# A change to a kernel

A Trainium2 kernel in raw Bass. Each change is traced through the code before it is run; then its result is given, and at the end why.

## The inputs

From the reference program:

~~~python
D_MODEL = 2048
BATCH = 1
SEQ = 256
DEPTH = 1
RET_HEADS = 8
RET_QK_DIM = 128
RET_V_DIM = 256
RET_QK_WIDTH = RET_HEADS * RET_QK_DIM
RET_V_WIDTH = RET_HEADS * RET_V_DIM
RET_CHUNK = 128
ROPE_BASE = 10000.0
S5_GROUP = 16
S5_WIDTH = D_MODEL // 2
S5_GROUPS = S5_WIDTH // S5_GROUP
S5_STATE = 64
DT_MIN = 1e-3
DT_MAX = 1e-1
D_FF = -(-8 * D_MODEL // (3 * 256)) * 256
NORM_EPS = 1e-6
GN_EPS = 1e-5
IN_SIZES = (RET_QK_WIDTH, RET_QK_WIDTH, RET_V_WIDTH, RET_V_WIDTH, S5_WIDTH, D_MODEL, D_MODEL)
IN_WIDTH = sum(IN_SIZES)
IN_SPLITS = tuple(int(s) for s in np.cumsum(IN_SIZES)[:-1])
BRANCH_WIDTH = D_MODEL // 2
N_BRANCH = 3
ATTN_HEAD_DIM = 128
ATTN_HEADS = BRANCH_WIDTH // ATTN_HEAD_DIM
ATTN_WIDTH = ATTN_HEADS * ATTN_HEAD_DIM
MOBA_BLOCK = 256
MOBA_TOPK = 3
QUERY_CHUNK = 64
GLA_HEADS = 4
GLA_VAL_DIM = BRANCH_WIDTH // GLA_HEADS
GLA_KEY_DIM = GLA_VAL_DIM // 2
GLA_KEY_WIDTH = GLA_HEADS * GLA_KEY_DIM
GLA_VAL_WIDTH = GLA_HEADS * GLA_VAL_DIM
CONV_K = 3
def setup_inputs(seed=0):
    out = dict(first_inputs(seed))
    for name, value in second_inputs(seed + 1).items():
        if name != "x":
            out[name + "_2"] = value
    return out
def setup_inputs(seed=0):
    import zlib
    import numpy as np
    out = dict(_drawn_inputs(seed))
    spreads = {}
    factors = {'ssm_a_re': 64.0,
     'norm1_w_2': 3.236,
     'gla_b_2': 8.0,
     'gla_norm_w_2': 40.344,
     'norm2_w_2': 16.528,
     'final_norm_w_2': 8.537}
    for name, (base, spread) in spreads.items():
        noise = np.random.default_rng([zlib.crc32(name.encode()), seed]).standard_normal(out[name].shape)
        drawn = base * np.exp(spread * noise) if base else spread * noise
        out[name] = __import__('jax').numpy.asarray(drawn.astype(out[name].dtype))
    for name, factor in factors.items():
        out[name] = (out[name] * factor).astype(out[name].dtype)
    return out
~~~

## The kernel

This version passes the check below. Parts that the changes do not touch are left out, as marked.

~~~python
from contextlib import ExitStack
import concourse.bass as bass
from concourse import mybir
F32 = mybir.dt.float32
F32R = mybir.dt.float32r
I32 = mybir.dt.int32
ALU = mybir.AluOpType
ACT = mybir.ActivationFunctionType
AX_X = mybir.AxisListType.X
P = 128
T = 256
D = 2048
# ... lines 13 to 35 left out
class Phase:
    def __init__(self, iters, blocks, outs, summed=False, beside=1):
        self.iters, self.blocks, self.outs, self.summed, self.beside = iters, blocks, outs, summed, beside
        self.opens = False
        self.tiles = [n for kind, n in blocks if kind == W]
        self.asides = len(blocks) - len(self.tiles)
        assert len(self.tiles) % SLOTS == 0 and outs % 2 == 0
        self.offsets = [sum(n for _, n in blocks[:j]) * P * P for j in range(len(blocks))]
        self.words = sum(n for _, n in blocks) * P * P
    def uses(self, g, m):
        return g * (len(self.tiles) // SLOTS) + (self.first_block // SLOTS + m // SLOTS + 1)
    def weight_count(self, g, m):
        return g * len(self.tiles) + (self.first_weight + m + 1)
    def out_count(self, g, o):
        return g * self.outs + (self.first_out + o + 1)
# ... lines 51 to 55 left out
    def tiles_of(self, m):
        return self.tiles[m] if m < len(self.tiles) else KT
def schedule():
    w = (W, KT)
    a = (ADA, KT)
    ph = {
        "ada": Phase(8, [w] * 4, 0, summed=True),
        "u": Phase(2, [w] * 4 + [a] * 2, 4, beside=2),
        "heads": Phase(4, [w, w, w, a, w, w, a, w, w, w, a, w, w, a, w, w, a], 12),
        "ret": Phase(4, [w] * 8, 8),
        "glu": Phase(4, [w, w, a] * 4, 12, beside=2),
# ... lines 67 to 80 left out
        ph[name].opens = True
    block = weight = out = 0
    aside = [0, 0]
    for p in ph.values():
        p.first_block, p.first_weight, p.first_out, p.first_aside = block, weight, out, list(aside)
# ... lines 86 to 91 left out
def one(n):
    return bass.ds(n, 1)
class Own:
    def __init__(self, eng, sem):
        self.eng, self.sem, self.base, self.per, self.g, self.k, self.shift = eng, sem, 0, 0, 0, 0, 0
# ... lines 97 to 103 left out
    def mark(self, ins):
        ins.then_inc(self.sem, 1)
        self.k += 1
        return self.g * self.per + (self.base + self.k - self.shift)
    def step(self, ins):
        self.eng.wait_ge(self.sem, self.mark(ins))
# ... lines 110 to 113 left out
def program(nc, dram, out):
    ph = schedule()
    with ExitStack() as ctx:
        def sb(stack, name, shape, dt=F32):
            return stack.enter_context(nc.sbuf_tensor(name, shape, dt))
        def sem(name):
            return ctx.enter_context(nc.semaphore(name))
        raw, hi, lo = [], [], []
        for s in range(SLOTS):
            with ExitStack() as shared:
                raw.append(sb(shared, f"ring_raw{s}", [P, KT, P]))
            lo.append(sb(ctx, f"ring_lo{s}", [P, KT, P], F32R))
            hi.append(sb(ctx, f"ring_hi{s}", [P, KT, P], F32R))
# ... lines 127 to 133 left out
        gain = sb(ctx, "gain", [P, 4, KT])
# ... lines 135 to 253 left out
                    go_rstd = sb(early, "go_rstd", [P, T])
                    att_q = [sb(early, f"att_q{i}", [P, T]) for i in range(2)]
                    att_k = [sb(early, f"att_k{i}", [P, T]) for i in range(2)]
                    att_v = [sb(early, f"att_v{i}", [P, T]) for i in range(2)]
                with ExitStack() as late:
                    mixed = sb(late, "mixed_split", [P, KT, 2 * T], F32R)
                    with ExitStack() as conv:
                        cb = sb(conv, "conv_b", [P, T])
                        cc = sb(conv, "conv_c", [P, T])
                        cu = sb(conv, "conv_u", [P, T])
                        cp = sb(conv, "conv_p", [P, T + 2])
                        cy = sb(conv, "conv_y", [P, T])
                    mg = [sb(late, f"mg{i}", [P, T]) for i in range(2)]
                    br = [sb(late, f"br{i}", [P, T]) for i in range(3)]
                    y_out = sb(late, "y_out", [P, T])
            with ExitStack() as ffn:
                f2 = sb(ffn, "ffn2_split", [P, FF, 2 * T], F32R)
                f2_a = [sb(ffn, f"ffn2_a{i}", [P, T]) for i in range(2)]
                f2_b = [sb(ffn, f"ffn2_b{i}", [P, T]) for i in range(2)]
                f2_t = [sb(ffn, f"ffn2_t{i}", [P, T]) for i in range(2)]
                y_down = sb(ffn, "y_down", [P, T])
        def bank(name):
            return ctx.enter_context(nc.psum_tensor(name, [P, 2 * T], F32))
        acc = [bank("acc0"), bank("acc1")]
        p_turn, p_score, p_o, p_norm, p_z, p_y = (bank(n) for n in ("p_turn", "p_score", "p_o", "p_norm", "p_z", "p_y"))
# ... lines 279 to 284 stand in the diff
        c_tanh, c_done = sem("c_tanh"), sem("c_done")
        sq_done, sums_done, std_done = sem("sq_done"), sem("sums_done"), sem("std_done")
        sq_used = sem("sq_used")
        n_done, n_hi, h_done = sem("n_done"), sem("n_hi"), sem("h_done")
        dve_own, act_own, pool_own = sem("dve_own"), sem("act_own"), sem("pool_own")
        s5_trig, s5_params = sem("s5_trig"), sem("s5_params")
        s5_b_in = [sem(f"s5_b_in{i}") for i in range(2)]
        s5_c_in = [sem(f"s5_c_in{i}") for i in range(2)]
        z_done, x_half, x_ready = sem("z_done"), sem("x_half"), sem("x_ready")
        scan_core, scan_done, y_part = sem("scan_core"), sem("scan_done"), sem("y_part")
        s5_y_done, s5_sq, s5_in, s5_tanh, s5_m, s5_hi, s5_done = (
            sem(n) for n in ("s5_y_done", "s5_sq", "s5_in", "s5_tanh", "s5_m", "s5_hi", "s5_done"))
        R = {n: sem("ret_" + n) for n in ("rope", "decay", "turned", "scored", "v_n", "masked", "summed", "o", "mean",
                                          "dev", "sq", "var", "std", "tanh", "out", "hi", "done")}
        A = {n: sem("att_" + n) for n in ("turned", "scored", "v_n", "max", "exp", "p", "p_turned", "p_t", "summed",
                                          "hi", "done")}
        B = {n: sem("gla_" + n) for n in ("qk", "turned", "scored", "v_n", "intra", "kv", "s1", "states", "summed", "o",
                                          "var", "std", "tanh", "out", "hi", "done")}
        B0 = {n: sem("gate_" + n) for n in ("hi", "lo", "down", "half", "ad", "z", "zb", "abs", "ln", "log", "cum", "decays", "norm", "zero")}
        gr_tanh, gs_tanh, gb_tanh, mm_done, mm_hi, mm_split = (
            sem(n) for n in ("gr_tanh", "gs_tanh", "gb_tanh", "mm_done", "mm_hi", "mm_split"))
        m_done = sem("m_done")
        f_tanh, f_done, f_hi, f_split = sem("f_tanh"), sem("f_done"), sem("f_hi"), sem("f_split")
        cv_done, cv_hi, cv_split = sem("cv_done"), sem("cv_hi"), sem("cv_split")
        t0_done, mt_done, mx_done, mx_hi, mx_split = (sem(n) for n in ("t0_done", "mt_done", "mx_done", "mx_hi", "mx_split"))
        y_done = sem("y_done")
        out_ready, out_sent = sem("out_ready"), sem("out_sent")
        aside_in, aside_free = [[sem(f"aside_{n}{k}") for k in range(2)] for n in ("in", "free")]
        aside = {"u": [aside_y, aside_r], "heads": [aside_y], "glu": [aside_u, aside_s], "out1": [aside_u, aside_s], "ffa": aside_f}
        BY_POOL = {"glu": (0, 1), "out1": (1,), "ffa": (1,)}
        aside_mul, mod_done = [sem("aside_mul0"), sem("aside_mul1")], sem("mod_done")
        aside_after = {"glu": (s5_done, HALF), "ffa": (y_done, KT)}
        BY_PE = (0, 2, 4)
        block = ctx.enter_context(nc.Block())
        def opening(g):
            return isinstance(g, int) and g == 0
        def bodies(eng, p, first=0, last=0):
            for g in range(first):
                yield g
            if p.iters - last == first + 1:
                yield first
            elif p.iters - last > first:
                with eng.Fori(first, p.iters - last) as g:
                    yield g
            for g in range(p.iters - last, p.iters):
                yield g
        S5_Z = [0, 2, 4, 6]
        S5_Y = [4, 6, 8, 10]
        S5_FIRST = {"heads": 0, "ret": 4}
        S5_TAIL = [m - len(ph["ret"].tiles) for m in S5_Y if m >= len(ph["ret"].tiles)]
        def s5_due(name, g, m, lead=0):
            n = len(ph[name].tiles)
            due = []
            for i, at in enumerate(S5_Y):
                back = (at - lead) // n
# ... lines 340 to 346 stand in the diff
            before = {"glu": (0, 0), "out1": (0, 8), "ffa": (0, 12)}[name]
            return ph[name].asides_in(i % 2) * g + (before[i % 2] + i // 2 + 1)
        @block.sync
        def _(sp):
            sp.dma_start(c_act[:], dram["c_rows"]).then_inc(c_in, 16)
            for name, p in ph.items():
                for g in bodies(sp, p, first=name in ("ada", "glu")):
                    m = i = 0
                    for at in GLU_OPENING if name == "glu" and opening(g) else range(len(p.blocks)):
                        (kind, n), offset = p.blocks[at], p.offsets[at]
                        src = dram["w_" + name][g, offset:offset + n * P * P].rearrange("(p c) -> p c", p=P)
                        if kind == W:
                            if not (p.summed and isinstance(g, int)):
                                sp.wait_ge(slot_free[m % SLOTS], p.uses(g, m) - 1)
                            sp.dma_start(raw[m % SLOTS][:, 0:n, :].rearrange("p k c -> p (k c)"),
                                         src).then_inc(raw_in[m % SLOTS], 16)
                            m += 1
                        else:
                            count = p.aside_count(g, i)
                            if name in aside_after:
                                sp.wait_ge(*aside_after[name])
                            k = i % p.beside
                            if not isinstance(count, int) or count > 1:
                                sp.wait_ge(aside_free[k], count - 1)
                            sp.dma_start(aside[name][k][:], src).then_inc(aside_in[k], 16)
                            i += 1
            for kt in range(0, KT, 2):
                sp.wait_ge(out_ready, kt + 2)
                sp.dma_start(out[kt:kt + 2].rearrange("k p t -> p k t"), x[:, kt:kt + 2, :]).then_inc(out_sent, 16)
            sp.wait_ge(out_sent, 16 * KT // 2)
        @block.tensor
        def _(pe):
            mm = nc.tensor.matmul
            def product(p, g, o, pieces):
                count = p.out_count(g, o)
                dst = acc[o % 2]
                if not isinstance(count, int) or count > 2:
                    pe.wait_ge(evac_done, count - 2)
                for i, (m, t0, n, moving, k0) in enumerate(pieces):
                    whole, s = p.tiles_of(m), m % SLOTS
                    if t0 == 0:
                        pe.wait_ge(lo_done, p.weight_count(g, m))
                    for t in range(n):
                        end = i == len(pieces) - 1 and t == n - 1
                        mm(dst[:], hi[s][:, t0 + t, :], moving[:, k0 + t, :], start=i == 0 and t == 0, stop=False,
                           skip_group_check=True)
                        ins = mm(dst[:, T:], lo[s][:, t0 + t, :], moving[:, k0 + t, 0:T], start=False, stop=end,
                                 skip_group_check=True)
                    if t0 + n == whole:
                        ins.then_inc(slot_free[s], 1)
                    elif i == len(pieces) - 1:
# ... lines 398 to 403 stand in the diff
                    pe.wait_ge(h_done, ready + t + 1)
                    for o in range(2):
                        mm(acc[o][:], hi[o][:, t, :], h[:, t, :], start=t == 0, stop=False, skip_group_check=True)
                        ins = mm(acc[o][:, T:], lo[o][:, t, :], h[:, t, 0:T], start=False, stop=t == KT - 1,
                                 skip_group_check=True)
                        if t == KT - 1:
                            ins.then_inc(slot_free[o], 1)
            def add_squares(stage):
                if stage:
                    pe.wait_ge(std_done, stage)
                for kt in range(KT):
                    pe.wait_ge(sq_done, KT * stage + kt + 1)
                    mm(p_norm[:, 0:T], ones[:], tile[kt % 2][:], start=kt == 0, stop=kt == KT - 1).then_inc(sq_used, 1)
            def add_features(stage):
                pe.wait_ge(sq_used, KT * (stage + 1))
                mm(p_norm[:, 0:T], ones[:], sq_sum[:], start=True, stop=True).then_inc(sums_done, 1)
            def s5_steps(name, g, m, tail=False):
                base = 4 * S5_FIRST[name]
                for i, tile in s5_due(name, g, m):
                    ut = g + tile // 4
                    pe.wait_ge(s5_c_in[i % 2], 32 * g + 16 * (tile // 2 + 1))
                    pe.wait_ge(scan_done, 4 * g + (tile + 1))
                    if i == 0 and not (isinstance(ut, int) and ut == 0):
                        pe.wait_ge(s5_y_done, ut)
                    for c in range(2):
# ... lines 429 to 553 left out
            def gate_down():
                pe.wait_ge(B0["lo"], 1)
# ... lines 556 to 653 left out
        def _(act):
# ... lines 655 to 657 left out
            def split_hi(p, g, m):
                n, s = p.tiles_of(m), m % SLOTS
                act.wait_ge(raw_in[s], p.uses(g, m) * 16)
                run(hi[s][:, 0:n, :], raw[s][:, 0:n, :], COPY).then_inc(hi_done, 1)
# ... lines 662 to 671 left out
            def ahead(p, g, m, end=False):
                if not (end and m + 2 >= len(p.tiles) or p.opens and opening(g) and m < 2):
                    split_hi(p, g, m + 2)
            def evacuated(p, g, o):
                act.wait_ge(evac_done, p.out_count(g, o))
            def ada_aside(name, g, i, tile):
# ... lines 678 to 682 left out
                run(mod[:, one(tile)], ada_sum[:, 5:6], ACT.Identity, bias=b_ada[:, one(tile)], scale=0.5).then_inc(mod_done, 1)
# ... lines 684 to 699 left out
            def split_h(stage, shift=None):
                with act.Fori(0, KT // 8) as q:
                    for b in range(8):
# ... lines 703 to 706 left out
                        else:
                            ins = run(h[:, k, 0:T], normed[:, k, T:], ACT.Identity, bias=mod[:, one(8 * q + (shift + b))])
# ... lines 709 to 769 left out
            def ret_step(r, g, i, n):
# ... lines 771 to 784 left out
                elif r == 5:
                    act.wait_ge(R["out"], n)
                    run(ret[:, 2 * g + i - 1, :, 0:T], o_t[:], COPY, scale=0.5).then_inc(R["hi"], 1)
            start()
            p = ph["u"]
            for g in range(p.iters):
                for m in range(4):
                    ahead(p, g, m)
# ... lines 793 to 795 left out
            for g in bodies(act, p, first=1):
                own.enter(4, g, first=1)
                for m in range(12):
                    i, r = divmod(m, 6)
                    ahead(p, g, m)
# ... lines 801 to 804 left out
                    if r == 3:
# ... lines 806 to 808 left out
                        run(scores[:, 0:T], lag[:], ACT.Exp, scale=log_g[:, one(n)])
                        run(scores[:, T:], lag[:, 0:P], ACT.Exp, scale=log_g[:, one(n)]).then_inc(R["decay"], 1)
# ... lines 811 to 814 left out
            for g in bodies(act, p, first=1, last=1):
                own.enter(4, g, first=1)
                for m in range(8):
                    ahead(p, g, m)
# ... lines 819 to 826 left out
                    if opening(g) and m < 3:
                        ret_step((1, 2, 4)[m], ph["heads"].iters, 0, HEADS)
                    s5_steps("ret", g, m, early=False)
                own.leave(1 if isinstance(g, int) else p.iters - 2)
            def gate_s(p, g, o, i):
                evacuated(p, g, o)
                tile_gate = gate[:, 4 * g + i, 0:T]
                run(tile_gate, tile_gate, ACT.Tanh, scale=0.5).then_inc(gs_tanh, 1)
            def glu_halves(p, g, o, m, i):
                half_out(p, g, o, m, part=4 * g + (i + 1))
                half_out(p, g, o + 1, m)
                evacuated(p, g, o + 1)
                run(val_b[:], val_b[:], ACT.Tanh, scale=0.5).then_inc(gb_tanh, 1)
            def merged_hi(g, i):
                act.wait_ge(mm_done, 4 * g + (i + 1))
                run(merged[:, 4 * g + i, 0:T], val_a[:], COPY, scale=0.5).then_inc(mm_hi, 1)
            p = ph["glu"]
            for g in bodies(act, p, first=1):
                if opening(g):
                    for m in range(4):
                        ahead(p, g, m)
                        half_out(p, g, m, m)
                        gate_s(p, g, m, m)
                        if m in S5_TAIL:
                            s5_steps("ret", ph["ret"].iters, m, early=False, tail=True)
# ... lines 852 to 859 stand in the diff
                    for i in range(4):
                        if i == 0:
                            ahead(p, g, 0)
                        half_out(p, g, 3 * i, 2 * i)
                        ahead(p, g, 2 * i + 1)
                        gate_s(p, g, 3 * i, i)
                        ada_aside("glu", g, i, 4 * g + (3 * KT + 8 + i))
                        glu_halves(p, g, 3 * i + 1, 2 * i + 1, i)
                        if i < 3:
                            ahead(p, g, 2 * i + 2)
                        merged_hi(g, i)
            def down(p, stage, y, blocks, updates=None):
                for g in bodies(act, p, last=updates == 3):
                    end = updates == 3 and isinstance(g, int)
                    for m in range(4 * blocks):
                        ahead(p, g, m, end)
                        if m % blocks == blocks - 1:
                            o = m // blocks
                            half_out(p, g, o, m)
                            if p.asides and o == 1:
                                ada_aside("out1", g, 1, 2 * g + (4 * KT + 9))
                            if updates is None:
                                evacuated(p, g, o)
                            else:
                                act.wait_ge(y_done, 4 * g + (16 * updates + o + 1))
                            square_of(stage, y[:, 4 * g + o, :], 4 * g + o, o % 2)
            def ffn(p, pair0, dst, first, a, t):
                for g in bodies(act, p, first=p.opens):
                    for i in range(4):
                        ahead(p, g, 2 * i)
                        half_out(p, g, 2 * i, 2 * i)
                        ahead(p, g, 2 * i + 1)
# ... lines 892 to 919 left out
            run(wa_hi[:], wa_raw[:], COPY).then_inc(B0["hi"], 1)
# ... lines 921 to 940 left out
            def att_step(r, g, i, n):
# ... lines 942 to 952 left out
                else:
                    act.wait_ge(A["summed"], n)
                    run(o_att[:, 4 * g + i - 1, 0:T], p_o[:, 0:T], COPY).then_inc(A["hi"], 1)
            p = ph["att"]
            for g in bodies(act, p, first=1):
                for m in range(12):
                    i, r = divmod(m, 3)
                    ahead(p, g, m)
# ... lines 961 to 967 left out
            def gla_step(r, g, i, n):
# ... lines 969 to 986 left out
                elif r == 5:
# ... lines 988 to 990 left out
                    ins.then_inc(B["hi"], 1)
            p = ph["gla"]
            for g in bodies(act, p, first=1):
                for m in range(12):
                    i, r = divmod(m, 6)
                    ahead(p, g, m)
# ... lines 997 to 1002 left out
            for g in bodies(act, p, first=1):
                for m in range(12):
                    ahead(p, g, m)
# ... lines 1006 to 1012 left out
            for g in bodies(act, p):
                for m in range(4):
                    ahead(p, g, m)
# ... lines 1016 to 1019 left out
            for g in bodies(act, p):
                for i in range(2):
                    ahead(p, g, 4 * i)
                    half_out(p, g, 5 * i, 4 * i)
                    ahead(p, g, 4 * i + 1)
                    evacuated(p, g, 5 * i)
                    run(mg[0][:], mg[0][:], ACT.Tanh, scale=0.5)
                    half_out(p, g, 5 * i + 1, 4 * i + 1)
                    ahead(p, g, 4 * i + 2)
                    evacuated(p, g, 5 * i + 1)
                    run(mg[1][:], mg[1][:], ACT.Tanh, scale=0.5).then_inc(mt_done, 1)
                    half_out(p, g, 5 * i + 2, 4 * i + 2, part=2 * g + (KT + i + 1))
                    half_out(p, g, 5 * i + 3, 4 * i + 2)
                    ahead(p, g, 4 * i + 3)
                    half_out(p, g, 5 * i + 4, 4 * i + 3)
                    act.wait_ge(mx_done, 2 * g + (i + 1))
                    run(mixed[:, 2 * g + i, 0:T], br[0][:], COPY, scale=0.5).then_inc(mx_hi, 1)
            down(ph["out2"], 5, x, 1, updates=2)
            std_of(5)
            split_hi(ph["ff2"], 0, 2)
            split_h(3)
            split_hi(ph["ff2"], 0, 3)
            ffn(ph["ff2"], FF, f2, 0, f2_a, f2_t)
            down(ph["down2"], 6, x, 3, updates=3)
            std_of(6)
        @block.vector
        def _(dve):
            v = nc.vector
# ... lines 1048 to 1057 stand in the diff
            def evac(p, g, o, dst, own_use=False):
                count = p.out_count(g, o)
                dve.wait_ge(half_done, count)
                tt(dst, acc[o % 2][:, 0:T], half[o % 2][:], ADD).then_inc(evac_done, 1)
                if own_use:
                    dve.wait_ge(evac_done, count)
            def ada(weights, landed, done, count, i, tile):
                dve.wait_ge(landed, 16 * count)
                v.tensor_tensor_reduce(weights, weights, c_act[:], 1.0, 0.0, MUL, ADD, ada_sum[:, i:i + 1]).then_inc(done, 1)
                dve.wait_ge(done, count)
                own.step(stt(mod[:, one(tile)], ada_sum[:, i:i + 1], 0.5, b_ada[:, one(tile)], MUL, ADD))
            def ada_aside(name, g, i, tile):
                k = i % ph[name].beside
                ada(aside[name][k][:], aside_in[k], aside_free[k], ph[name].aside_count(g, i), i, tile)
            def one_plus(i, n, t0):
                own.step(stt(gain[:, i, :], mod[:, t0:t0 + KT], 1.0, gains[:, n, :], ADD, MUL))
            def gated(i, n, t0):
                own.step(tt(gain[:, i, :], mod[:, t0:t0 + KT], gains[:, n, :], MUL))
            def inverse_std(stds):
# ... lines 1077 to 1083 stand in the diff
                    dve.wait_ge(n_hi, k + (16 * stage + 1))
                    if shift is None:
                        ins = tt(h[:, k, T:], normed[:, k, T:], h[:, k, 0:T], SUB)
                    else:
                        ins = stt(h[:, k, T:], normed[:, k, T:], mod[:, one(shift_at)], h[:, k, 0:T], ADD, SUB)
                    ins.then_inc(h_done, 1)
                LEAD, STEP = 2, 7
                for k in range(LEAD):
                    scaled(k)
                with dve.Fori(0, (KT - LEAD) // STEP) as q:
                    for b in range(STEP):
                        scaled(STEP * q + (b + LEAD))
                        split(STEP * q + b, STEP * q + ((shift or 0) + b))
                for k in range(KT - LEAD, KT):
                    split(k, (shift or 0) + k)
            def residual(y, i, stds):
                inverse_std(stds)
                with dve.Fori(0, KT // 4) as q:
                    own.enter(4, q)
                    marks = []
                    for b in range(4):
                        k = 4 * q + b
                        marks.append(own.mark(stt(y[:, k, :], y[:, k, :], gain[:, i, one(k)], rstd[:], MUL, MUL)))
                    for b in range(4):
                        k = 4 * q + b
# ... lines 1109 to 1116 left out
                t = [s5_t[:, n, :] for n in range(12)]
                tt(t[1], s5_a[:, 0, :], t[0], MUL)
                own.step(tt(t[2], s5_a[:, 1, :], t[0], MUL))
                half_op(t[5], t[2], 1.0 / TURN, MUL)
                half_op(t[5], t[5], ROUND, ADD)
                half_op(t[5], t[5], -ROUND, ADD)
                own.step(stt(t[3], t[5], -TURN_HI, t[2], MUL, ADD))
                own.step(stt(t[3], t[5], -TURN_LO, t[3], MUL, ADD))
                tt(t[6], s5_a[:, 0, :], s5_a[:, 0, :], MUL)
                own.step(tt(t[7], s5_a[:, 1, :], s5_a[:, 1, :], MUL))
                own.step(tt(t[6], t[6], t[7], ADD))
                v.reciprocal(t[6], t[6])
                v.tensor_scalar(t[3], t[3], PI_IN, -PI_IN, ALU.min, ALU.max).then_inc(s5_params, 1)
            v.memset(ones[:], 1.0).then_inc(ones_set, 1)
            v.memset(eps[:, 0:1], NORM_EPS)
            v.memset(eps[:, 1:2], GN_EPS).then_inc(ones_set, 1)
            dve.wait_ge(c_tanh, 1)
            own.step(stt(c_act[:], c_tanh_half[:], 1.0, c_act[:], ADD, MUL))
            dve.wait_ge(bias_in, 16)
            p = ph["ada"]
            for g in bodies(dve, p, first=1):
                own.enter(4, g, first=1)
                for j in range(4):
                    ada(raw[j][:].rearrange("p k c -> p (k c)"), raw_in[j], slot_free[j], p.uses(g, j), j, 4 * g + j)
                own.leave(1 if isinstance(g, int) else p.iters - 1)
# ... lines 1142 to 1150 stand in the diff
            for g in range(p.iters):
                for o in range(4):
                    ahead(p, g, o)
                    if o >= 2:
                        ada_aside("u", g, o - 2, 2 * g + (2 * KT + o - 2))
                    evac(p, g, o, u[:, 4 * g + o, :])
            def carry_on(xs, now, to, frm):
                re, neg_im = xs[:, 0, :], xs[:, 1, :]
                stt(re[:, to], re[:, frm], now[:, 0:1], re[:, to], MUL, ADD)
                own.step(stt(neg_im[:, to], neg_im[:, frm], now[:, 0:1], neg_im[:, to], MUL, ADD))
                stt(re[:, to], neg_im[:, frm], now[:, 1:2], re[:, to], MUL, ADD)
                return stt(neg_im[:, to], re[:, frm], now[:, 2:3], neg_im[:, to], MUL, ADD)
            def s5_last(name, g, m):
                for i, tile in s5_due(name, g, m, lead=1):
                    dve.wait_ge(scan_core, 4 * g + (tile + 1))
                    carry_on(s5_x[i % 2], s5_now[i % 2], slice(2, T, 2), slice(1, T - 1, 2)).then_inc(scan_done, 1)
            def s5_steps(name, g, m, tail=False):
                first = S5_FIRST[name]
                if not tail and m in S5_Z:
                    i = S5_Z.index(m)
                    s = 4 * g + (4 * first + i)
                    dve.wait_ge(x_half, s + 1)
                    xs, now = s5_x[i % 2], s5_now[i % 2]
                    stt(xs[:, 0, :], p_z[:, 0:T], now[:, 32:33], xs[:, 0, :], MUL, ADD)
                    own.step(stt(xs[:, 1, :], p_z[:, T:], now[:, 33:34], xs[:, 1, :], MUL, ADD))
                    carry_on(xs, now, slice(1, T, 2), slice(0, T, 2)).then_inc(x_ready, 1)
                if (S5_TILES // HALF - 1) in [i for i, _ in s5_due(name, g, m)]:
# ... lines 1178 to 1180 left out
                    stt(s5_y[:], u[:, ut, :], s5_d[:, one(ut)], p_y[:, 0:T], MUL, ADD).then_inc(s5_y_done, 1)
# ... lines 1182 to 1187 left out
                    stt(y_ssm[:, ut, T:], s5_y[:], 0.5, y_ssm[:, ut, 0:T], MUL, SUB).then_inc(s5_done, 1)
# ... lines 1189 to 1199 left out
            def ret_after(r, g, i, n):
# ... lines 1201 to 1206 left out
                elif r == 5:
                    dve.wait_ge(R["hi"], n)
                    done = ret[:, 2 * g + i - 1, :, :]
                    stt(done[:, :, T:], o_t[:], 0.5, done[:, :, 0:T], MUL, SUB).then_inc(R["done"], 1)
# ... lines 1211 to 1218 left out
            for g in bodies(dve, p, first=1):
                prev = [not opening(g), True]
                own.enter(2 + len(ADA_AT) + 4 * 3 + 1 + 2 * sum(prev), g, first=1)
                for m in range(12):
# ... lines 1223 to 1228 left out
                    ahead(p, g, m)
# ... lines 1230 to 1244 left out
            for g in bodies(dve, p, first=1):
                own.enter(4 * 2 + (3 + 2 if opening(g) else 4 + 1), g, first=1)
                for m in range(8):
                    s5_last("ret", g, m)
                    ahead(p, g, m)
# ... lines 1250 to 1260 left out
                        stt(m_ret[:, d, :], m_ret[:, d, :], 1.0, val_a[:], ADD, MUL).then_inc(m_done, 1)
                        dve.wait_ge(m_done, d + 1)
                    s5_steps("ret", g, m)
                own.leave(1 if isinstance(g, int) else p.iters - 1)
            gated(1, 1, 2 * KT)
            p = ph["glu"]
            def glu_merge(p, g, o, i):
                d = 4 * g + i
                evac(p, g, o, val_a[:])
                evac(p, g, o + 1, val_b[:], own_use=True)
                dve.wait_ge(gb_tanh, d + 1)
                own.step(stt(val_b[:], val_b[:], 1.0, val_a[:], ADD, MUL))
                own.step(stt(gate[:, d, 0:T], gate[:, d, 0:T], 1.0, val_b[:], ADD, MUL))
                stt(val_a[:], gate[:, d, 0:T], 0.5, m_ret[:, d, :], MUL, ADD).then_inc(mm_done, 1)
            def merged_lo(g, i):
                d = 4 * g + i
                dve.wait_ge(mm_hi, d + 1)
                stt(merged[:, d, T:], val_a[:], 0.5, merged[:, d, 0:T], MUL, SUB).then_inc(mm_split, 1)
            for g in bodies(dve, p, first=1):
                own.enter(4 * 2 + 2 * opening(g), g, first=1)
                if opening(g):
                    for m in range(4):
                        ahead(p, g, m)
                        evac(p, g, m, gate[:, 4 * g + m, 0:T])
                        if m in S5_TAIL:
                            s5_steps("ret", ph["ret"].iters, m, tail=True)
# ... lines 1287 to 1296 stand in the diff
                        if i == 0:
                            ahead(p, g, 0)
                        evac(p, g, 3 * i, gate[:, 4 * g + i, 0:T])
                        ahead(p, g, 2 * i + 1)
                        glu_merge(p, g, 3 * i + 1, i)
                        if i < 3:
                            ahead(p, g, 2 * i + 2)
                        merged_lo(g, i)
                own.leave(1 if opening(g) else p.iters - 1)
            p = ph["out1"]
            for g in bodies(dve, p):
                own.enter(1, g)
                for o in range(4):
                    ahead(p, g, o)
                    evac(p, g, o, y1[:, 4 * g + o, :])
                    if o == 0:
                        ada_aside("out1", g, 0, 2 * g + (4 * KT + 8))
                own.leave(p.iters)
            dve.wait_ge(mod_done, 16 + 4)
            one_plus(2, 2, 4 * KT)
            residual(y1, 1, 2)
            split_lo(ph["ffa"], 0, 2)
            norm(1, 3, lambda k: gain[:, 2, one(k)], 3 * KT)
            split_lo(ph["ffa"], 0, 3)
            def ffn(name, pair0, dst, first, a, b, t, with_ada=False):
                p = ph[name]
                for g in bodies(dve, p, first=p.opens):
                    own.enter(4 + 2 * with_ada, g, first=p.opens)
                    for i in range(4):
                        f = 4 * g + i
                        ahead(p, g, 2 * i)
# ... lines 1328 to 1330 left out
                        ahead(p, g, 2 * i + 1)
# ... lines 1332 to 1336 left out
                        stt(dst[:, f + first, T:], a[i % 2][:], 0.5, dst[:, f + first, 0:T], MUL, SUB).then_inc(f_split, 1)
# ... lines 1338 to 1343 left out
            for g in bodies(dve, p):
                for m in range(12):
                    ahead(p, g, m)
# ... lines 1347 to 1349 left out
            split_lo(ph["att"], 0, 2)
            norm(2, 5, lambda k: gains[:, 4, one(k)])
            split_lo(ph["att"], 0, 3)
            dve.wait_ge(late_in, 16 * 9)
            dve.wait_ge(B0["hi"], 1)
            tt(wa_lo[:], wa_raw[:], wa_hi[:], SUB).then_inc(B0["lo"], 1)
            v.tensor_scalar(gla_norm[:], gla_norm[:], 0.5, None, MUL).then_inc(B0["norm"], 1)
# ... lines 1357 to 1359 left out
            def gate_log():
# ... lines 1361 to 1363 left out
                own.step(stt(a_in[:], a_in[:], 0.0, a_out[:], ALU.min, SUB))
# ... lines 1365 to 1376 left out
            def att_after(r, g, i, n):
                if r == 0:
                    dve.wait_ge(A["scored"], n)
                    slope = slopes[:, one(4 * g + i - 1)]
# ... lines 1381 to 1384 left out
                elif r == 2:
                    dve.wait_ge(A["hi"], n)
                    done = o_att[:, 4 * g + i - 1, :]
                    tt(done[:, T:], p_o[:, 0:T], done[:, 0:T], SUB).then_inc(A["done"], 1)
            p = ph["att"]
            for g in bodies(dve, p, first=1):
                peeled = opening(g)
                own.enter(3 * (3 if peeled else 4) + 2 * peeled, g, first=1)
                for m in range(12):
# ... lines 1394 to 1397 left out
                    ahead(p, g, m)
# ... lines 1399 to 1415 left out
            def gla_after(r, g, i, n):
# ... lines 1417 to 1427 left out
                elif r == 5:
                    dve.wait_ge(B["hi"], n)
                    for j in range(2):
                        done = o_gla[:, head, j, :]
                        ins = stt(done[:, T:], go[:, j, :], gla_norm[:, j:j + 1], done[:, 0:T], MUL, SUB)
                    ins.then_inc(B["done"], 1)
            p = ph["gla"]
            for g in bodies(dve, p, first=1):
                prev = [not opening(g), True]
                own.enter(3 * sum(prev) + 3 * opening(g), g, first=1)
                for m in range(12):
                    i, r = divmod(m, 6)
                    n = 2 * g + i
                    ahead(p, g, m)
# ... lines 1442 to 1460 left out
            for g in bodies(dve, p, first=1):
                own.enter(4 * 4 + 3 * opening(g), g, first=1)
                for m in range(12):
                    ct, r = 4 * g + m // 3, m % 3
                    ahead(p, g, m)
# ... lines 1466 to 1472 left out
                    elif r == 2:
# ... lines 1474 to 1478 left out
                        tt(y_conv[:, ct, T:], cy[:], y_conv[:, ct, 0:T], SUB).then_inc(cv_split, 1)
                own.leave(1 if isinstance(g, int) else p.iters - 1)
            p = ph["mrg0"]
            for g in bodies(dve, p, first=1):
                for m in range(4):
                    ahead(p, g, m)
# ... lines 1485 to 1489 left out
            for g in bodies(dve, p):
                own.enter(2 * 2, g)
                for i in range(2):
                    d = 2 * g + i
                    for r in range(5):
                        if r in (0, 1, 2, 4):
                            ahead(p, g, 4 * i + min(r, 3))
# ... lines 1497 to 1505 left out
                    stt(mx[:, T:], br[0][:], 0.5, mx[:, 0:T], MUL, SUB).then_inc(mx_split, 1)
                own.leave(p.iters)
            def into_residual(name, y, updates, blocks, last=0):
                p = ph[name]
                for g in bodies(dve, p, last=last):
                    for m in range(4 * blocks):
                        ahead(p, g, m, last and isinstance(g, int))
                        if m % blocks == blocks - 1:
                            o = m // blocks
# ... lines 1515 to 1519 left out
            norm(3, 6, lambda k: gains[:, 5, one(k)])
            split_lo(ph["ff2"], 0, 2)
            split_lo(ph["ff2"], 0, 3)
            ffn("ff2", FF, f2, 0, f2_a, f2_b, f2_t)
            into_residual("down2", y_down, 3, 3, last=1)
            inverse_std(7)
# ... lines 1526 to 1528 left out
        def _(pool):
# ... lines 1530 to 1544 left out
            def s5_powers():
                MUL, ADD, SUB = ALU.mult, ALU.add, ALU.subtract
# ... lines 1547 to 1561 left out
                own.step(tt(t[11], t[7], a_im, MUL))
                tt(t[8], t[8], t[9], ADD)
                own.step(tt(t[10], t[10], t[11], SUB))
                tt(s5_p[:, :, 32], t[8], t[6], MUL)
                own.step(tt(t[10], t[10], t[6], MUL))
                scaled(s5_p[:, :, 33], s5_p[:, :, 32], -1.0)
                own.step(scaled(s5_p[:, :, 34], t[10], -1.0))
                for k in range(LEVELS):
                    re, im, neg, again = power[k]
                    scaled(neg, im, -1.0)
                    ins = scaled(again, re, 1.0)
                    if k + 1 < LEVELS:
                        tt(t[5], re, re, MUL)
                        tt(t[6], im, im, MUL)
                        own.step(tt(t[7], re, im, MUL))
                        scaled(power[k + 1][1], t[7], 2.0)
                        own.step(tt(power[k + 1][0], t[5], t[6], SUB))
                ins.then_inc(s5_params, 1)
            def ada_aside(name, g, i):
                buffer, k = aside[name][i % 2], i % 2
                pool.wait_ge(aside_in[k], 16 * ph[name].aside_count(g, i))
                tt(buffer[:], buffer[:], c_act[:], ALU.mult).then_inc(aside_mul[k], 1)
            RUN = 16
            up = [(d, 2 * d - 1, 2 * d) for d in (2, 4, 8)]
            across = [(d, d + RUN - 1, RUN) for d in (16, 32, 64, 128)]
# ... lines 1587 to 1592 stand in the diff
                    pool.wait_ge(x_ready, 2 * g + (i + 1))
                    xs = s5_x[i]
                    for level, (back, first, stride) in enumerate(levels):
                        n = (T - 1 - first) // stride + 1
                        end = first + stride * (n - 1) + 1
                        to = slice(first, end, stride)
                        frm = slice(first - back, end - back, stride)
                        k = back.bit_length() - 1
                        by = s5_now[i][:, 4 * k:4 * k + 4].rearrange("p (a c) -> p a c", c=2)
                        prod = s5_prod[:, :, :, 0:n]
                        own.step(tt(prod, xs[:, :, frm].unsqueeze(1).to_broadcast([P, 2, 2, n]),
                                    by.unsqueeze(3).to_broadcast([P, 2, 2, n]), ALU.mult))
                        own.step(tt(xs[:, :, to], prod[:, :, 0, :], xs[:, :, to], ALU.add))
                        ins = tt(xs[:, :, to], prod[:, :, 1, :], xs[:, :, to], ALU.add)
                        if level == len(levels) - 1:
                            ins.then_inc(scan_core, 1)
                        else:
                            own.step(ins)
                    pool.wait_ge(scan_core, 2 * g + (i + 1))
                own.leave(S5_TILES // 2)
            for g in bodies(pool, ph["glu"]):
                for i in range(4):
                    ada_aside("glu", g, i)
            clear_sum(1)
            for g in bodies(pool, ph["out1"]):
# ... lines 1618 to 1630 left out
def layouts(i):
    import numpy as np
    ph = schedule()
    a = {k: np.asarray(v) for k, v in i.items()}
    out = {}
    def put(name, blocks):
        p = ph[name]
        flat = np.empty((p.iters, p.words), np.float32)
        it = iter(blocks)
        for g in range(p.iters):
            for off, (kind, n) in zip(p.offsets, p.blocks):
# ... lines 1642 to 1739 left out
~~~

## The check

Each version is built for the chip and then run in the instruction-level simulator with its race detector on. The run must end, and the outputs must be finite and agree with the reference within bounds. A version can fail by a data race, a semaphore race, a deadlock, NaN or inf, wrong values, a read of memory that it has not written, or a refusal by the build. The simulator fills memory that was never written with NaN and refuses most reads of bytes that still belong to an earlier tile. The race detector takes semaphore waits and drains, with what follows from them, as order. Queue order serves between TensorE's matmuls and transposes, except in the row-tile case below; on another engine it does not order a compute instruction's write after an earlier compute instruction's read, whatever the distance. It also counts as data races, when nothing orders them, two engines on one PSUM bank and 32-partition quadrant, reads included; two matmuls from different row tiles of one tiling mode into one bank and quadrant; and two Pool instructions in which different Q7 cores both read or both write the same 16 partitions, the cores being counted from each operand's start partition. A wait on an engine's compute instruction covers its earlier compute instructions. Most reads of SBUF or PSUM bytes last written under another tensor's name are refused, padding included.

## Change 1, to the kernel above

~~~diff
--- before.py
+++ after.py
@@ -279,6 +279,7 @@
         raw_in = [sem(f"raw_in{s}") for s in range(SLOTS)]
         slot_free = [sem(f"slot_free{s}") for s in range(SLOTS)]
         hi_done, lo_done = sem("hi_done"), sem("lo_done")
+        first_lo = sem("first_lo")
         half_done, evac_done = sem("half_done"), sem("evac_done")
         c_in, x_in, bias_in, start_in, late_in = (sem(n) for n in ("c_in", "x_in", "bias_in", "start_in", "late_in"))
         ones_set, part_done = sem("ones_set"), sem("part_done")
@@ -340,7 +341,7 @@
                 if (at - lead) % n == m and not (back and opening(g)):
                     due.append((i, 4 * (S5_FIRST[name] - back) + i))
             return due
-        GLU_OPENING = [0, 1, 3, 4, 6, 7, 2, 9, 5, 10, 8, 11]
+        GLU_OPENING = [0, 1, 3, 4, 6, 7, 9, 2, 10, 5, 8, 11]
         ret_flat = ret[:].rearrange("p h j c -> p (h j) c")
         gla_flat = o_gla[:].rearrange("p h j c -> p (h j) c")
         def pool_count(name, g, i):
@@ -398,6 +399,8 @@
                         ins.then_inc(part_done, 1)
             def opening_pair(p, ready):
                 pe.wait_ge(lo_done, p.weight_count(0, 1))
+                if not p.first_out:
+                    pe.wait_ge(first_lo, 1)
                 if p.first_out:
                     pe.wait_ge(evac_done, p.first_out)
                 for t in range(KT):
@@ -852,8 +855,8 @@
                         if m + 1 in S5_TAIL:
                             s5_steps("ret", ph["ret"].iters, m, early=True, tail=True)
                     for i in range(4):
+                        glu_halves(p, g, 4 + 2 * i, 4 + i, i)
                         ahead(p, g, 4 + i)
-                        glu_halves(p, g, 4 + 2 * i, 4 + i, i)
                         merged_hi(g, i)
                         ada_aside("glu", g, i, 4 * g + (3 * KT + 8 + i))
                 else:
@@ -1048,10 +1051,10 @@
             own = Own(dve, dve_own)
             tt, stt = v.tensor_tensor, v.scalar_tensor_tensor
             MUL, ADD, SUB = ALU.mult, ALU.add, ALU.subtract
-            def split_lo(p, g, m):
+            def split_lo(p, g, m, blocks=1):
                 n, s = p.tiles_of(m), m % SLOTS
                 dve.wait_ge(hi_done, p.weight_count(g, m))
-                tt(lo[s][:, 0:n, :], raw[s][:, 0:n, :], hi[s][:, 0:n, :], SUB).then_inc(lo_done, 1)
+                tt(lo[s][:, 0:n, :], raw[s][:, 0:n, :], hi[s][:, 0:n, :], SUB).then_inc(lo_done, blocks)
             def ahead(p, g, m, end=False):
                 if not (end and m + 2 >= len(p.tiles) or p.opens and opening(g) and m < 2):
                     split_lo(p, g, m + 2)
@@ -1077,7 +1080,8 @@
                 dve.wait_ge(std_done, stds)
                 own.step(v.reciprocal(rstd[:], rstd[:]))
             def norm(stage, stds, by, shift=None):
-                inverse_std(stds)
+                if stds:
+                    inverse_std(stds)
                 def scaled(k):
                     stt(normed[:, k, T:], x[:, k, :], by(k), rstd[:], MUL, MUL).then_inc(n_done, 1)
                 def split(k, shift_at):
@@ -1142,9 +1146,9 @@
                 if isinstance(g, int):
                     s5_angles()
             one_plus(0, 0, KT)
-            split_lo(ph["u"], 0, 0)
-            split_lo(ph["u"], 0, 1)
-            norm(0, 1, lambda k: gain[:, 0, one(k)], 0)
+            inverse_std(1)
+            split_lo(ph["u"], 0, 1, blocks=2)
+            norm(0, None, lambda k: gain[:, 0, one(k)], 0)
             split_lo(ph["u"], 0, 2)
             split_lo(ph["u"], 0, 3)
             p = ph["u"]
@@ -1287,10 +1291,10 @@
                         if m + 1 in S5_TAIL:
                             s5_last("ret", ph["ret"].iters, m)
                     for i in range(4):
-                        ahead(p, g, 4 + i)
                         if i:
                             dve.wait_ge(mm_split, i)
                         glu_merge(p, g, 4 + 2 * i, i)
+                        ahead(p, g, 4 + i)
                         merged_lo(g, i)
                 else:
                     for i in range(4):
@@ -1587,6 +1591,9 @@
             down = [(d, 3 * d - 1, 2 * d) for d in (8, 4, 2)]
             levels = up + across + down
             s5_powers()
+            p, n = ph["u"], ph["u"].tiles_of(0)
+            pool.wait_ge(hi_done, p.weight_count(0, 0))
+            tt(lo[0][:, 0:n, :], raw[0][:, 0:n, :], hi[0][:, 0:n, :], ALU.subtract).then_inc(first_lo, 1)
             with pool.Fori(0, S5_TILES // 2) as g:
                 own.enter(2 * (3 * len(levels) - 1), g)
                 for i in range(2):
~~~

### Trace

1. The hunks in order.
- `first_lo`: one more semaphore.
- `GLU_OPENING`: SP's load order for the first `glu` body.
- `opening_pair`: an added `pe.wait_ge(first_lo, 1)` when `p.first_out` is 0.
- ACT, `glu` opening: `glu_halves` before `ahead(p, g, 4 + i)`.
- DVE `split_lo`: a `blocks` argument, which becomes the `lo_done` increment.
- DVE `norm`: `inverse_std` is skipped when `stds` is falsy.
- DVE before `u`: `inverse_std(1)`, then `split_lo(ph["u"], 0, 1, blocks=2)`, then `norm(0, None, ...)`. The tile 0 split is gone.
- DVE, `glu` opening: `ahead` moves behind `glu_merge`.
- Pool, after `s5_powers()`: a wait on `hi_done` and a subtraction from `raw[0]`, `hi[0]` into `lo[0]`, incrementing `first_lo`.

2. Semaphore total. `ada` uses `raw[j]` for j = 0..3, so SLOTS is at least 4; taking 4, the printed names add up to about 137, plus one. The Trainium skill gives 256 per NeuronCore. Some of those are reserved; 138 likely still fits.

3. Who writes `lo[0]` for `u`, tile 0? Pool runs `tt(lo[0][:, 0:n, :], raw[0]..., hi[0]..., ALU.subtract)` with n = `tiles_of(0)` = KT, so the whole block is written under the name `lo`. `raw[s]` is entered in a stack that closes before `lo[s]` is entered, so `lo[s]` may take the raw bytes. The subtraction then runs in place over identical patterns, the same form that `split_lo` has. PE reads `lo[0]` in `opening_pair` after `first_lo` 1, and that instruction completes only when its writes have landed. All operands are in SBUF, which Pool can access, and the argument order matches the Pool call `tt(buffer[:], buffer[:], c_act[:], ALU.mult)`.

4. Are Pool's reads ordered after their writers? `pool.wait_ge(hi_done, p.weight_count(0, 0))` needs ACT's `split_hi(u, 0, 0)`, which itself waits for `raw_in[0]`. DMA to ACT to Pool is a chain. DVE uses the same `weight_count(0, 0)` formula in the old call, so the number is the same. Every Pool operand starts at partition 0, so the Q7 cores keep their own partitions.

5. Can slot 0 be overwritten while Pool still works? The next load into `raw[0]` is `u`, g = 1, m = 0, behind `slot_free[0]` at `uses(1, 0) - 1`. That increment is on PE's last matmul of `opening_pair` with o = 0, after PE's `first_lo` wait. ACT's next write of `hi[0]` waits for that load, and DVE's next write of `lo[0]` waits for ACT. All are behind Pool's instruction.

6. Does `lo_done` keep its counts? Let w be `first_weight`. Formerly tiles 0 and 1 gave w+1 and w+2. Now tile 1 alone adds 2, landing on w+2 when `lo[1]` is complete. `opening_pair` waits for `weight_count(0, 1)` = w+2, and tiles 2 and 3 give w+3 and w+4. No printed wait needs w+1 alone. DVE is the only incrementer, so no wait is met by different increments. `u` has `first_out` 0 because `ada` has 0 outs, so PE takes the `first_lo` wait there; the later phases that open with this pair have a nonzero `first_out` and skip it.

7. Is an increment of 2 on a VectorE instruction legal? The Trainium skill's overview says that compute semaphores increment by 1, beside a firm rule of 16 for DMA. It does not say whether a build refuses 2. Every printed compute increment is 1, so nothing printed settles this. It remains a build risk, with `then_inc(lo_done, blocks)` as its line.

8. DVE before `u`. `inverse_std(1)` waits `std_done` 1 and runs the reciprocal through `own.step`, so `rstd` is complete before `scaled` reads it. `norm(0, None, ..., 0)` skips the second reciprocal, which would otherwise invert twice. The number of `own` steps is unchanged. Could `std_done` 1 depend on the moved split? PE's `add_squares` and `add_features` wait on `sq_done` and `sq_used`, not on `lo_done`. ACT's side of it is in left-out lines, but `split_hi` needs only `raw_in`, and those slots were freed by DVE's `ada` earlier. No cycle appears.

9. Can Pool be late for ever? It must leave `s5_powers()` before `first_lo`. That needs DVE's `s5_params`, given from the `ada` part, and ACT's trigonometric values. PE's opening now waits on Pool, and ACT's `u` loop waits on PE through `half_out`. A cycle would need ACT to make those values after its `u` loop. The place is in left-out lines; `start()` stands before the `u` loop, and nothing printed puts them later. Held open as a small deadlock risk. The new Pool instruction has no `own` mark, so the `own.enter` count of the scan loop is untouched; the new names `p` and `n` do no harm, since the loop reassigns `n` before use.

10. `GLU_OPENING`. The blocks of `glu` are w0 w1 a0 w2 w3 a1 w4 w5 a2 w6 w7 a3. The new list reads w0..w5, w6, a0, w7, a1, a2, a3. Weights and asides each stay in order, so `m` and `i` pair with the right offsets, and each of the 12 indices occurs once. w6 waits for the release of tile 2, and w7 for tile 3; both are consumed by the gate products o = 2 and 3, before any aside. a0 waits for `s5_done` HALF, whose last steps are in the tail: S5_Y 8 and 10 modulo 8 give m = 0 and 2, before the second loop. The wait still stands before every aside load, so the reused buffers stay guarded.

11. `glu` opening by hand.
- i = 0: PE needs tile 4, split by `ahead(p, g, 2)`. ACT makes the halves, DVE evacuates o = 4 and 5, ACT gives `gb_tanh`, DVE gives `mm_done`. ACT then splits tile 6, DVE follows on `hi_done`, and ACT `merged_hi` meets `mm_done`. ACT's aside needs a0, issued after w6.
- i = 1: tile 5 came from `ahead(p, g, 3)`; the new split is tile 7, whose load precedes a1.
- i = 2: PE needs tile 6, split at i = 0. `ahead(6)` wants tile 0 of g = 1. SP first issues a2, behind a0's release at ACT's i = 0, and a3, behind a1's at i = 1. Both are past. The load itself waits for tile 4's release, at o = 5.
- i = 3: tile 7 was split at i = 1; `ahead(7)` needs tile 5 released, at o = 7.

No trip closes a cycle, and both engines make the same eight split steps in the same order.

12. Did the moved `ahead` carry a needed wait for `val_a` or `val_b`? At i = 0 DVE's `evac` waits `half_done` for o = 4, which is later on ACT than everything in the first loop. DVE's own last printed reader of `val_a`, the `m_ret` update, is followed by a wait on `m_done`. For i ≥ 1, `dve.wait_ge(mm_split, i)` covers `merged_lo`, whose `mm_hi` wait covers ACT's read. `val_b` is settled by `own.step` and `gb_tanh`. Two `own` steps per `glu_merge` remain, so `own.enter` agrees.

13. Weighing. No data race, count error or unwritten read follows from the printed lines. The riskiest new access is PE's read of Pool-written `lo[0]`, closed by `pe.wait_ge(first_lo, 1)`. What remains is whether the build takes an increment of 2 on a compute instruction, and then where ACT makes the S5 trigonometric values. The forecast is a pass.

Verdict before the run: it passes the check (chance of passing: 80 in 100).

### Result

The version passed the check.

## Why change 1 passed

A near version failed with a semaphore race:

~~~text
SemaphoreRace: DVE (I-14175) increments semaphore 109:lo_done from 2 to 3 and is not ordered after PE (I-1332)'s wait for it >= 2, which can be met by Pool (I-18536) (incremented it to 1) and also by this update: on hardware the wait may pass after either.
~~~

From that version to this one:

~~~diff
--- before.py
+++ after.py
@@ -280,4 +280,5 @@
         slot_free = [sem(f"slot_free{s}") for s in range(SLOTS)]
         hi_done, lo_done = sem("hi_done"), sem("lo_done")
+        first_lo = sem("first_lo")
         half_done, evac_done = sem("half_done"), sem("evac_done")
         c_in, x_in, bias_in, start_in, late_in = (sem(n) for n in ("c_in", "x_in", "bias_in", "start_in", "late_in"))
@@ -399,4 +400,6 @@
             def opening_pair(p, ready):
                 pe.wait_ge(lo_done, p.weight_count(0, 1))
+                if not p.first_out:
+                    pe.wait_ge(first_lo, 1)
                 if p.first_out:
                     pe.wait_ge(evac_done, p.first_out)
@@ -1049,8 +1052,8 @@
             tt, stt = v.tensor_tensor, v.scalar_tensor_tensor
             MUL, ADD, SUB = ALU.mult, ALU.add, ALU.subtract
-            def split_lo(p, g, m):
+            def split_lo(p, g, m, blocks=1):
                 n, s = p.tiles_of(m), m % SLOTS
                 dve.wait_ge(hi_done, p.weight_count(g, m))
-                tt(lo[s][:, 0:n, :], raw[s][:, 0:n, :], hi[s][:, 0:n, :], SUB).then_inc(lo_done, 1)
+                tt(lo[s][:, 0:n, :], raw[s][:, 0:n, :], hi[s][:, 0:n, :], SUB).then_inc(lo_done, blocks)
             def ahead(p, g, m, end=False):
                 if not (end and m + 2 >= len(p.tiles) or p.opens and opening(g) and m < 2):
@@ -1145,5 +1148,5 @@
             one_plus(0, 0, KT)
             inverse_std(1)
-            split_lo(ph["u"], 0, 1)
+            split_lo(ph["u"], 0, 1, blocks=2)
             norm(0, None, lambda k: gain[:, 0, one(k)], 0)
             split_lo(ph["u"], 0, 2)
@@ -1591,5 +1594,5 @@
             p, n = ph["u"], ph["u"].tiles_of(0)
             pool.wait_ge(hi_done, p.weight_count(0, 0))
-            tt(lo[0][:, 0:n, :], raw[0][:, 0:n, :], hi[0][:, 0:n, :], ALU.subtract).then_inc(lo_done, 1)
+            tt(lo[0][:, 0:n, :], raw[0][:, 0:n, :], hi[0][:, 0:n, :], ALU.subtract).then_inc(first_lo, 1)
             with pool.Fori(0, S5_TILES // 2) as g:
                 own.enter(2 * (3 * len(levels) - 1), g)
~~~

The change moves the split of `u` tile 0 to Pool while DVE still splits tile 1, so PE's first products need writes from two engines. `opening_pair` now waits for each separately: `pe.wait_ge(lo_done, p.weight_count(0, 1))`, met by DVE alone through `blocks=2`, and `pe.wait_ge(first_lo, 1)`, met by Pool alone.

In the near version Pool's split also incremented `lo_done`, and DVE's tile 1 added 1. The message has Pool (I-18536) raising it to 1, and DVE (I-14175) raising it from 2 to 3 without being ordered after PE (I-1332)'s wait for 2. I-14175 is likely the split of tile 2. If Pool is late, DVE's tiles 1 and 2 alone bring the count to 2, and PE may read `lo[0]` before Pool has written it (not run).

The deciding rule comes from the message: a wait must not be reachable by an alternative update that is ordered neither after it nor after the increments that it counts. Here tile 1 lands `lo_done` on 2, and all its increments come from DVE. The total matches the old one, so later `weight_count` waits keep their numbers. `p.first_out` is 0 only for the `u` opening among the `opening_pair` phases, because `ada` has no outputs.

On a chip. No chip run of this version is shown, and a pass in the simulator leaves that open.

The trace in hindsight. The forecast was right. Steps 3 and 6 decided it: Pool's write is covered by `first_lo`, and `lo_done` has DVE as its only incrementer and keeps its totals. Recounted, the printed semaphores come to 137 before the addition, and the `GLU_OPENING` order and the slot numbers hold. The pass settles step 7's doubt for build and simulator only, namely that an increment of 2 on a VectorE instruction is accepted, and step 9's doubt about a cycle through ACT's S5 values in this version. Step 9 rested on left-out lines, as did part of step 8, where ACT's side of `std_done` is not printed.

To carry over. When one of several blocks counted by a shared semaphore moves to another engine, check whether the other engine's later increments can reach the waited value without it. A separate semaphore for the moved block, with the old total kept on the shared one, closes this case.
